# A change to a kernel

A Trainium2 kernel in raw Bass. Each change is traced through the code before it is run; then its result is given, and at the end why.

## The inputs

From the reference program:

~~~python
D_MODEL = 2048
BATCH = 1
SEQ = 256
DEPTH = 2
MIX = D_MODEL
HALF = MIX // 2
HEAD_DIM = 128
N_HEADS = HALF // HEAD_DIM
POOL_WINDOWS = (2, 4, 8, 16)
POOL_GROUPS = len(POOL_WINDOWS)
POOL_GW = HALF // POOL_GROUPS
MOBA_BLOCK = 256
MOBA_TOPK = 3
MOBA_Q_CHUNK = 64
DSA_TOPK_MAX = 256
DSA_IDX_HEADS = 8
DSA_IDX_DIM = 64
DSA_Q_CHUNK = 128
CONV_WIDTH = 31
N_EVEN = (DEPTH + 1) // 2
N_ODD = DEPTH // 2
EVEN_WIDTHS = (HALF, HALF, HALF, HALF, MIX)
EVEN_IN = 4 * HALF + MIX
ODD_WIDTHS = (HALF, HALF, HALF, DSA_IDX_HEADS * DSA_IDX_DIM, DSA_IDX_HEADS, DSA_IDX_DIM, HALF, HALF, MIX)
ODD_IN = 5 * HALF + DSA_IDX_HEADS * DSA_IDX_DIM + DSA_IDX_HEADS + DSA_IDX_DIM + MIX
EPS = 1e-6
NEG_INF = -1e30
kernel_name = 'hybrid_pool_moba_dsa_conformer_trunk'
_drawn_inputs = setup_inputs
def setup_inputs(seed: int = 0) -> dict:
    key = jax.random.key(seed)
    ks = jax.random.split(key, 18)
    f32 = jnp.float32
    def nrm(k, shape, s):
        return jax.random.normal(k, shape, f32) * s
    return {
        'x': nrm(ks[0], (BATCH, SEQ, D_MODEL), 1.0),
        'c': nrm(ks[1], (BATCH, D_MODEL), 1.0),
        'norm_g': 1.0 + nrm(ks[2], (DEPTH, D_MODEL), 0.02),
        'ada_w': nrm(ks[3], (DEPTH, D_MODEL, 3 * D_MODEL), 0.5 * D_MODEL ** -0.5),
        'ada_b': nrm(ks[4], (DEPTH, 3 * D_MODEL), 0.02),
        'w_out': nrm(ks[5], (DEPTH, MIX, D_MODEL), MIX ** -0.5),
        'ev_w_in': nrm(ks[6], (N_EVEN, D_MODEL, EVEN_IN), D_MODEL ** -0.5),
        'pool_w': nrm(ks[7], (N_EVEN, POOL_GROUPS, POOL_GW, POOL_GW), POOL_GW ** -0.5),
        'pool_scale': 1.0 + nrm(ks[8], (N_EVEN, HALF), 0.1),
        'moba_qn': 1.0 + nrm(ks[9], (N_EVEN, HEAD_DIM), 0.02),
        'moba_kn': 1.0 + nrm(ks[10], (N_EVEN, HEAD_DIM), 0.02),
        'od_w_in': nrm(ks[11], (N_ODD, D_MODEL, ODD_IN), D_MODEL ** -0.5),
        'dsa_qn': 1.0 + nrm(ks[12], (N_ODD, HEAD_DIM), 0.02),
        'dsa_kn': 1.0 + nrm(ks[13], (N_ODD, HEAD_DIM), 0.02),
        'conv_w': nrm(ks[14], (N_ODD, CONV_WIDTH, HALF), CONV_WIDTH ** -0.5),
        'conv_b': nrm(ks[15], (N_ODD, HALF), 0.02),
        'conv_ln_g': 1.0 + nrm(ks[16], (N_ODD, HALF), 0.02),
        'conv_ln_b': nrm(ks[17], (N_ODD, HALF), 0.02),
    }
def setup_inputs(seed=0):
    import zlib
    import numpy as np
    out = dict(_drawn_inputs(seed))
    spreads = {}
    factors = {'norm_g': 5.089,
     'ada_b': 2.986,
     'pool_scale': 3.602,
     'moba_qn': 8.0,
     'moba_kn': 8.0,
     'dsa_qn': 8.0,
     'dsa_kn': 8.0,
     'conv_b': 8.0,
     'conv_ln_g': 8.0,
     'conv_ln_b': 8.0}
    for name, (base, spread) in spreads.items():
        noise = np.random.default_rng([zlib.crc32(name.encode()), seed]).standard_normal(out[name].shape)
        drawn = base * np.exp(spread * noise) if base else spread * noise
        out[name] = __import__('jax').numpy.asarray(drawn.astype(out[name].dtype))
    for name, factor in factors.items():
        out[name] = (out[name] * factor).astype(out[name].dtype)
    return out
~~~

## The kernel

This version passes the check below. Parts that the changes do not touch are left out, as marked.

~~~python
from contextlib import ExitStack
import concourse.bass as bass
from concourse import mybir
F32 = mybir.dt.float32
F32R = mybir.dt.float32r
ALU = mybir.AluOpType
ACT = mybir.ActivationFunctionType
AX_X = mybir.AxisListType.X
P = 128
D_MODEL = 2048
SEQ = 256
HALF = D_MODEL // 2
KC = D_MODEL // P
HC = HALF // P
QT = SEQ // P
EPS = 1e-6
BIG = 2.56e32
NEG_INF = -1e30
DSA_SEL = SEQ // 4
IDX_HEADS = 8
IDX_DIM = 64
CONV_WIDTH = 31
PAD = CONV_WIDTH - 1
KEYS = P + SEQ
U0, Q0, V0, G0, O0 = 0, 8, 24, 32, 48
AB1, QI1, KW1, Q1, V1, G1, O1 = 64, 80, 84, 85, 101, 109, 125
N_SLABS = 141
AHEAD = 2
K0, K1 = Q0 + 8, Q1 + 8
PIECE = 1024
UNITS = D_MODEL // P
GROUP = 4
FIRST = 4 * UNITS
PIECES = [("h", 0, 0), ("h", 0, 1), ("h", 0, 2), ("h", 0, 3), ("h", 1, 0), ("h", 1, 1), ("gate", 0, 0),
          ("gate", 0, 1), ("h", 1, 2), ("h", 1, 3), ("gate", 1, 0), ("gate", 1, 1)]
UNIT_RATES = ((10, 34, 2), (34, 37, 1), (37, 38, 2), (38, 43, 1), (43, 44, 2), (44, 46, 1), (46, 57, 2),
              (57, 58, 1), (58, 61, 2), (61, 62, 1), (62, 70, 1), (70, 72, 2), (110, 111, 2), (112, 113, 2), (115, 117, 1), (121, 125, 1), (125, 132, 2))
H_PIECE = {0: (0, 1, 2, 3), 1: (4, 5, 8, 9)}
GATE = {0: 6, 1: 10}
# ... lines 40 to 46 stand in the diff
C_NORM = C_C + KC
C_ADAB = C_NORM + 2 * KC
C_PSC = C_ADAB + len(PIECES) * HC
C_QK = C_PSC + HC
C_CW = C_QK + 4
C_CB = C_CW + HC * CONV_WIDTH
C_LG = C_CB + HC
C_LB = C_LG + HC
N_PAR = C_LB + HC
def shift_col(layer, j):
    return HC * H_PIECE[layer][j // GROUP] + 4 * (j % GROUP // 2) + 2 + j % 2
def units_at(w):
    first = 4 * UNITS
    for w0, w1, rate in UNIT_RATES:
        if w0 <= w < w1:
            return first + rate * (w - w0), rate
        first += rate * (w1 - w0)
    return None, 0
def conv_plan():
    ops = [(2 * m + s, k) for m in range(HC // 2) for k in range(CONV_WIDTH) for s in range(2)]
    plan, n = {}, 0
    for w0, w1, taps in ((72, 86, 7), (86, 94, 8), (94, 98, 3), (98, 101, 8), (101, 102, 4), (102, 104, 7),
                         (104, 106, 4), (106, 110, 6)):
        for w in range(w0, w1):
            plan[w] = ops[n:n + taps]
            assert all(w > max(AB1 + 2 * j + 1, AB1 + WIDE[1] - 1) for j, _ in plan[w])
            n += taps
    assert n >= len(ops)
    return plan
def build(nc, xT, params, pool_w, w_slabs, ada_units, x1_dram, outT):
    ctx = ExitStack()
    with ctx:
        def sb(name, shape, dt=F32):
            return ctx.enter_context(nc.sbuf_tensor(name, shape, dt))
        def sem(name):
            return ctx.enter_context(nc.semaphore(name))
# ... lines 83 to 86 left out
        acc = sb("acc", [P, 2, PIECE])
        hhi = sb("hhi", [P, KC, SEQ], F32R)
        hlo = sb("hlo", [P, KC, SEQ], F32R)
        with ExitStack() as early:
            pre = early.enter_context(nc.sbuf_tensor("pre", [P, RING - 4, PIECE], F32))
        both_g = sb("both_g", [P, KC, 2, SEQ], F32R)
        ghi, glo = both_g[:, :, 0, :], both_g[:, :, 1, :]
        X = sb("X", [P, KC, SEQ])
# ... lines 95 to 106 left out
        ones = sb("ones", [P, P])
# ... lines 108 to 111 left out
        cact = sb("cact", [P, KC])
# ... lines 113 to 118 left out
        nm = sb("nm", [P, 2, QT])
        ls = sb("ls", [P, 2, QT])
        rl = sb("rl", [P, 2, QT])
        m8 = sb("m8", [P, QT, 8])
        wi = sb("wi", [P, QT, IDX_HEADS])
        lnh = sb("lnh", [P, 2 * HC])
        qgain = sb("qgain", [P, 2])
        ksum = sb("ksum", [P, QT, HC])
        rc = sb("rc", [P, 16])
        psum = [ctx.enter_context(nc.psum_tensor(f"bank{i}", [P, 512], F32)) for i in range(8)]
        Z, S, PT, O, M, XB = psum[0:2], psum[2:4], psum[4], psum[5], psum[6], psum[7]
        squares = SP[:, 0, 0:SEQ]
        VX = V[:].rearrange("p a (b t) -> p (a b) t", t=SEQ)
        KT = X[:, HC:2 * HC, :].rearrange("p a t -> p (a t)").rearrange("p (q n) -> p q n", q=QT)
        PW = V[:].rearrange("p a (b c) -> p (a b) c", c=512).rearrange("p g (k n) -> p g k n", k=2)
        poolA, poolB = (t[:].rearrange("p a b -> p (a b)")[:, 0:2 * (SEQ + 16)].rearrange("p (c t) -> p c t", c=2)
                        for t in (SP, PTs))
        par_in, pw_in = sem("par_in"), sem("pw_in")
        x_in = [sem(f"x_in{i}") for i in range(2)]
        raw_in = [sem(f"raw_in{i}") for i in range(4)]
        wide_in = [sem(f"wide_in{i}") for i in range(4)]
        ada_in = [sem(f"ada_in{i}") for i in range(RING)]
        hi_done = sem("hi_done")
        lo_done = sem("lo_done")
        pe_half = sem("pe_half")
        z_free = [sem(f"z_free{i}") for i in range(2)]
        ada_done = sem("ada_done")
# ... lines 146 to 151 stand in the diff
        pool_self = sem("pool_self")
        dve_seq = sem("dve_seq")
        act_seq = sem("act_seq")
        sq_done = sem("sq_done")
        stat_done = sem("stat_done")
        var_ready = sem("var_ready")
        root_done = sem("root_done")
        diag_ready = sem("diag_ready")
        spread = sem("spread")
        rr_ready = sem("rr_ready")
        r_copied = sem("r_copied")
        q_read = sem("q_read")
        s_read = sem("s_read")
        xr_done = sem("xr_done")
        h_done = sem("h_done")
        hhi_done = sem("hhi_done")
        hlo_done = sem("hlo_done")
        qk_stat = sem("qk_stat")
        tanh_done = sem("tanh_done")
        gated = sem("gated")
        ghi_done, glo_done = sem("ghi_done"), sem("glo_done")
        gain_ready = sem("gain_ready")
        xr_in = [sem(f"xr_in{i}") for i in range(4)]
        store = [sem(f"store{i}") for i in range(4)]
        last_store = sem("last_store")
        d_ready, pool_mm, pool_out = sem("d_ready"), sem("pool_mm"), sem("pool_out")
        kdiag, kb_done, kmul = sem("kdiag"), sem("kb_done"), sem("kmul")
# ... lines 179 to 196 left out
        def now(w, t):
            return w if t is None else w + 2 * t
        def unit_slot(n):
            return n % RING if n < FIRST else n % 4
        def unit_uses(n, t):
            uses = n // RING + 1 if n < FIRST else -(-FIRST // RING) + (n - FIRST) // 4 + 1
            return uses if t is None else uses + t
        def unit_at(n):
            slot = unit_slot(n)
            return ada[:, slot, :] if slot < 4 else pre[:, slot - 4, :]
        def half_slot(w, half):
            return (2 * w + half) % 4
        def half_uses(w, half, t):
            n = (2 * (w - UNSPLIT) + half) // 4 + 1
            return n if t is None else n + t
        def x_written(eng, layer, count):
            last = (O0, O1)[layer] + count - 1
            for w in (last - 1, last):
# ... lines 215 to 219 left out
        def bank_uses(w, t):
            return w // 2 if t is None else w // 2 + t
# ... lines 222 to 224 left out
            return home.rearrange("p (k n) -> p k n", n=P)
        def load_wide(eng, i):
            if i >= 4:
                eng.wait_ge(pe_half, wide_done(i - 4))
            eng.dma_start(wide_tiles(i), w_slabs[i:i + 1].rearrange("a p k n -> p (a k) n"))\
               .then_inc(wide_in[i % 4], 16)
        def sums(p, j):
            return M if p < 2 and j >= HC // 2 else O
        def load_slab(eng, w, t):
            for half in range(2):
                slot = half_slot(w, half)
                if w >= UNSPLIT + 2:
                    eng.wait_ge(lo_done, 2 * now(w, t) + half + 1)
                elif not half:
                    eng.wait_ge(pe_half, wide_done(w - 4))
                k0 = K0 if w < V0 else K1
                if k0 <= w < k0 + HC:
                    second = (w - k0) % 2
                    k = 8 * second + 4 * half
                    eng.dma_start(raw[:, slot].rearrange("p (a k) n -> p a (k n)", a=2),
                                  w_slabs[bass.ds(now(w - second, t), 2), :, k:k + 4, :]
                                  .rearrange("a p k n -> p a (k n)")).then_inc(raw_in[slot], 16)
                    continue
                eng.dma_start(raw[:, slot], w_slabs[bass.ds(now(w, t), 1), :, 8 * half:8 * half + 8, :]
                              .rearrange("a p k n -> p (a k) n")).then_inc(raw_in[slot], 16)
        @block.sync
        def _(sp):
# ... lines 252 to 270 stand in the diff
                                 .rearrange("a p n -> p a n")).then_inc(ada_in[unit_slot(unit)], 16)
            load_units(0, 4, None)
            for part in range(2):
                sp.dma_start(X[:, HC * part:HC * (part + 1), :], xT[:, HC * part:HC * (part + 1), :])\
                  .then_inc(x_in[part], 16)
            load_units(4, UNITS - 4, None)
            load_wide(sp, 0)
            load_units(UNITS, 3, None)
            load_wide(sp, 1)
            load_units(UNITS + 3, 4, None)
            load_wide(sp, 2)
            load_units(UNITS + 7, 9, None)
            load_wide(sp, 3)
            for i, first, last in ((4, 0, 3), (5, 3, 8), (6, 8, 11), (7, 11, 13), (8, 13, 16)):
                load_halves(2, first, last)
                load_wide(sp, i)
            for i, first, last in ((9, 0, 8), (10, 8, 12), (11, 12, 16)):
                load_units(3 * UNITS + first, last - first, None)
                load_wide(sp, i)
            def step(w, t):
                load_slab(sp, w + AHEAD, t)
                load_units(*units_at(w), t)
            for w0, w1 in ((10, 14), (14, 22), (22, 34), (34, 48), (48, 62), (62, 72),
                           (72, 91), (91, 99), (99, 110), (110, 125), (125, 131),
                           (131, 132), (132, N_SLABS - AHEAD)):
                if w0 in (10, 34, 48, 62, 110, 131):
                    for w in range(w0, w1):
                        step(w, None)
                else:
                    run(sp, w0, w1, step)
            for j in range(KC - 4, KC):
                w = O1 + j
                sp.wait_ge(z_free[w % 2], w // 2 + 2)
                sp.dma_start(outT[:, j:j + 1, :], X[:, j:j + 1, :]).then_inc(last_store, 16)
            sp.wait_ge(last_store, 4 * 16)
        @block.gpsimd
        def _(pool):
# ... lines 308 to 312 left out
            pool.memset(acc[:, 0, :], 0.0).then_inc(acc_zero, 1)
            pool.memset(acc[:, 1, :], 0.0).then_inc(acc_zero, 1)
            pool.memset(tab[:], 1.0).then_inc(const, 1)
            pool.memset(ones[:], 1.0).then_inc(const, 1)
# ... lines 317 to 327 left out
            def clear(piece):
                pool.wait_ge(mod_sum, piece - 1)
                pool.memset(acc[:, piece % 2, :], 0.0).then_inc(acc_zero, 1)
# ... lines 331 to 338 left out
            def load_x(layer, m):
# ... lines 340 to 343 left out
                elif layer == 0:
# ... lines 345 to 407 left out
        def _(act):
# ... lines 409 to 431 left out
            def full_h(chunks):
                for j in chunks:
                    col = shift_col(0, j)
                    act.wait_ge(xr_done, j + 1)
# ... lines 436 to 439 left out
            def upper_h(layer, chunks):
                for j in chunks:
                    col = shift_col(layer, j)
                    act.wait_ge(xr_done, KC * layer + j + 1)
# ... lines 444 to 476 left out
            def tanh_gate(w, t, g0, layer):
                product(w, t)
                i = KC * layer + now(w, t) - g0
                if t is not None or i >= 2:
# ... lines 481 to 491 left out
            def attend(layer, i):
# ... lines 493 to 509 left out
                if 0 <= i - 2 < HC:
                    a = HC * layer + i - 2
                    act.wait_ge(pv_done, a + 1)
                    act.activation(X[:, i - 2, :], O[:, 0:SEQ], ACT.Copy).then_inc(o_copied, 1)
# ... lines 514 to 616 left out
            def step_ab(w, t):
# ... lines 618 to 620 left out
                if w % 2 == 0:
                    if t is not None or pair > 0:
                        act.wait_ge(u_done, pair if t is None else pair + t)
# ... lines 624 to 703 left out
        def _(pe):
            for b in range(2):
                pe.sem_inc(z_free[b], 1)
            mm = nc.tensor.matmul
            def keep_warm(count, out=PT[:, 0:P]):
                for _ in range(count):
                    mm(out, ones[:], ident[:], start=True, stop=True)
            def slab(w, t, ahi, alo, gated_last=None, between=None):
                out = Z[w % 2][:, 0:SEQ]
                pe.wait_ge(z_free[w % 2], bank_uses(w, t) + 1)
                for half in range(2):
                    s = half_slot(w, half)
                    pe.wait_ge(lo_done, 2 * now(w, t) + half + 1 + 4)
                    for k in range(8):
                        c = 8 * half + k
                        if gated_last is not None and c >= KC - 2:
                            pe.wait_ge(glo_done, gated_last - KC + c + 1)
                        mm(out, whi[:, s, k, :], ahi[:, c, :], start=(c == 0), stop=False)
                        mm(out, whi[:, s, k, :], alo[:, c, :], start=False, stop=False)
                        last = mm(out, wlo[:, s, k, :], ahi[:, c, :], start=False, stop=(c == KC - 1))
                        if between is not None and c < KC - 1:
                            between(c)
                    last.then_inc(pe_half, 1)
            def slab_both(w, t, gated_last=None, between=None):
                out = Z[w % 2]
                pe.wait_ge(z_free[w % 2], bank_uses(w, t) + 1)
                for half in range(2):
                    s = half_slot(w, half)
                    pe.wait_ge(lo_done, 2 * now(w, t) + half + 1 + 4)
                    for k in range(8):
                        c = 8 * half + k
                        if gated_last is not None and c >= KC - 2:
                            pe.wait_ge(glo_done, gated_last - KC + c + 1)
                        if c:
                            mm(out[:, 0:SEQ], wlo[:, s, k, :], ghi[:, c, :], start=False, stop=False,
                               skip_group_check=True)
                        last = mm(out[:], whi[:, s, k, :], flat(both_g[:, c]), start=(c == 0), stop=(c == KC - 1),
                                  skip_group_check=True)
                        if c == 0:
                            mm(out[:, 0:SEQ], wlo[:, s, k, :], ghi[:, c, :], start=False, stop=False,
                               skip_group_check=True)
                        if between is not None and c < KC - 1:
                            between(c)
                    last.then_inc(pe_half, 1)
            def wide_chunk(layer, w0, c):
                count = WIDE[layer]
                pe.wait_ge(hhi_done, KC * layer + c + 1)
                for s in range(count):
                    half, k = (count * c + s) // 8, (count * c + s) % 8
                    slot = half_slot(w0, half)
                    if s == 0 or k == 0:
                        pe.wait_ge(lo_done, 2 * w0 + half + 1 + 4)
                    mm(wide(s), whi[:, slot, k, :], hhi[:, c, :], start=(c == 0 and s % 2 == 0), stop=False,
                       skip_group_check=True)
                    mm(wide(s), wlo[:, slot, k, :], hhi[:, c, :], start=False, stop=False, skip_group_check=True)
                pe.wait_ge(hlo_done, KC * layer + c + 1)
                for s in range(count):
                    half, k = (count * c + s) // 8, (count * c + s) % 8
                    last = mm(wide(s), whi[:, half_slot(w0, half), k, :], hlo[:, c, :], start=False,
# ... lines 763 to 771 stand in the diff
                    last = mm(wide(s), wide_tiles(i)[:, k, :], X[:, c, :], start=(c == 0 and s % 2 == 0),
                              stop=(c == KC - 1), skip_group_check=True)
                    if k % 8 == 7:
                        last.then_inc(pe_half, 1)
            def slab_h(w, t):
                slab(w, t, hhi, hlo)
            def slab_g(w, t):
                slab(w, t, ghi, glo)
            def by_token(bank, chunk, first, last):
                for q in range(QT):
                    ins = mm(bank[:, q:q + 1], chunk[:, q * P:(q + 1) * P], ones[:, 0:1],
                             start=(first and q == 0), stop=last, skip_group_check=True)
                return ins
            def x_stat(i, runtime=None):
                pe.wait_ge(sq_done, (i if runtime is None else runtime) + 1)
                by_token(M, T[:, i % 2, :], i % KC == 0, i % KC == KC - 1).then_inc(stat_done, 1)
            def spread_token(i):
                pe.wait_ge(diag_ready, i + 1)
                for q in range(QT):
                    ins = mm(XB[:, q * P:(q + 1) * P], ones[:], KD[:, q, :], start=True, stop=True)
                ins.then_inc(spread, 1)
            def reduce_part(p, j, half=False):
                if j == 0 and not half:
                    pe.wait_ge(ada_done, UNITS * (p + 1) + 4)
                    if p >= 1:
                        pe.wait_ge(mod_done, p)
                    if p >= 6:
                        pe.wait_ge(o_copied, HC if p < 10 else 2 * HC)
                ins = mm(sums(p, j)[:, j:j + 1], acc[:, p % 2, j * P:(j + 1) * P], ones[:, 0:1], start=True, stop=True)
                if j == HC - 1:
                    ins.then_inc(mod_sum, 1)
                return ins
            def reduce_piece(p):
                for j in range(HC):
                    reduce_part(p, j)
            def with_piece(p):
                return lambda c: c < HC and reduce_part(p, c)
            def qk_stats(w, t, q0):
                pe.wait_ge(z_free[w % 2], bank_uses(w, t) + 2)
                for q in range(QT):
                    ins = mm(M[:, bass.ds(q * KC + now(w, t) - q0, 1)], T[:, w % 2, q * P:(q + 1) * P],
                             ones[:, 0:1], start=True, stop=True)
                ins.then_inc(qk_stat, 1)
            def pool_product(g):
# ... lines 816 to 820 left out
                for o in range(2):
                    for k in range(2):
                        ins = mm(PT[:, o * SEQ:(o + 1) * SEQ], PW[:, g, k, o * P:(o + 1) * P],
                                 Y[:, 2 * g + k, :], start=(k == 0), stop=(k == 1))
                ins.then_inc(pool_mm, 1)
            def slab_v(w, v0, keys=False):
# ... lines 827 to 831 left out
                for half in range(2):
                    s = half_slot(w, half)
                    pe.wait_ge(lo_done, 2 * w + half + 1 + 4)
                    for k in range(4):
# ... lines 836 to 840 left out
                        for q in range(QT):
# ... lines 842 to 844 left out
                            mm(out, hhi[:, c, tokens], upper, start=(c == 0 and q == 0), stop=False,
                               skip_group_check=True)
                            mm(out, hlo[:, c, tokens], upper, start=False, stop=False, skip_group_check=True)
                            last = mm(out, hhi[:, c, tokens], lower, start=False, stop=(c == KC - 1),
                                      skip_group_check=True)
                    last.then_inc(pe_half, 1)
            def attend(layer, v0, w):
                i = w - v0 - 3
                if 0 <= i + 1 < HC:
# ... lines 854 to 857 left out
                    for q in range(QT):
                        ins = nc.tensor.transpose(M[:, q * P:(q + 1) * P], KD[:, q, :], ident[:])
                    ins.then_inc(kb_done, 1)
                if 0 <= i < HC:
# ... lines 862 to 868 left out
                    mm(S[a % 2][:, 0:P], X[:, i, 0:P], keys[:, 0, :], start=True, stop=True)
                    mm(S[a % 2][:, P:KEYS].rearrange("p (a n) -> p a n", a=2), X[:, i, P:SEQ], keys,
# ... lines 871 to 878 left out
                        pe.wait_ge(pool_out, HC)
                    for keys in range(0, KEYS, P):
                        ins = nc.tensor.transpose(PT[:, keys:keys + P], SP[:, a % 2, keys:keys + P], ident[:])
                    ins.then_inc(pt_done, 1)
                if 0 <= i - 2 < HC:
                    a, h = HC * layer + i - 2, i - 2
                    pe.wait_ge(pt_copied, a + 1)
                    b = (v0 + h // 2) % 2
                    pe.wait_ge(z_free[b], (v0 + 1 - b) // 2 + 1 + 2 * (h // 4 + 1))
                    pe.wait_ge(mod_done, 6 if layer == 0 else 10)
                    if a:
                        pe.wait_ge(o_copied, a)
                    mm(O[:, 0:SEQ], V[:, 0, h * P:(h + 1) * P], PTs[:, a % 2, 0:SEQ], start=True, stop=False)
                    mm(O[:, P:SEQ], V[:, 1, h * P:(h + 1) * P], PTs[:, a % 2, SEQ:KEYS],
                       start=False, stop=True).then_inc(pv_done, 1)
            def logits(hh):
                c, p0 = hh // 2, IDX_DIM * (hh % 2)
                keys = KW if p0 == 0 else KI
                if hh == 0:
                    pe.wait_ge(z_free[KW1 % 2], KW1 // 2 + 2)
                    pe.wait_ge(s_read, 8)
                if hh == 1:
                    pe.wait_ge(ki_in, 16)
                if hh >= 2:
                    pe.wait_ge(relu, hh - 1)
                mm(S[hh % 2][:, 0:P], QI[p0:p0 + IDX_DIM, c, 0:P], keys[p0:p0 + IDX_DIM, 0:P],
                   start=True, stop=True)
# ... lines 906 to 947 stand in the diff
                def step(w, t):
                    slab_h(w, t)
                    qk_stats(w - 1, t, q0)
                return step
            slab_h(12, None)
            for i in range(4):
                pe.wait_ge(q_read, i + 1)
                for q in range(QT):
                    ins = mm(M[:, q * KC + i:q * KC + i + 1], (T, SG)[i // 2][:, i % 2, q * P:(q + 1) * P],
                             ones[:, 0:1], start=True, stop=True)
                ins.then_inc(qk_stat, 1)
            slab_h(13, None)
            qk_stats(12, None, Q0)
            slab_stat(Q0)(14, None)
            pool_product(0)
            slab_stat(Q0)(15, None)
            for w in range(K0, V0):
                slab_v(w, K0, keys=True)
                if w == K0:
                    qk_stats(w - 1, None, Q0)
                if w < K0 + 2:
                    pool_product(w - K0 + 1)
                if w == 20:
                    reduce_piece(4)
            for w in range(V0, G0 + 5):
                if w == V0 + 4:
                    reduce_piece(5)
# ... lines 975 to 982 left out
            slab(42, None, hhi, hlo, between=with_piece(6))
# ... lines 984 to 987 left out
            slab(50, None, ghi, glo, between=with_piece(7))
            run(pe, 51, AB1, slab_g)
            pe.wait_ge(stat_done, 2 * KC - 2)
            by_token(M, squares, True, False)
            x_stat(2 * KC - 2)
            for j in range(4):
                reduce_part(8, j)
            x_stat(2 * KC - 1)
            for j in range(4, HC):
                reduce_part(8, j)
            keep_warm(4)
            spread_token(1)
            keep_warm(6)
            pe.wait_ge(s_added, HC)
            for c in range(KC):
                if c == 2 * GROUP:
# ... lines 1004 to 1020 left out
            for w in range(V1, 117):
                if w < G1:
                    slab_v(w, V1)
                elif w == 113:
                    pe.wait_ge(ln_sq, 1)
                    slab(w, None, hhi, hlo, between=lambda c: c < HC and
# ... lines 1027 to 1031 left out
                if w == 110:
                    pe.wait_ge(conv_seq, N_TAPS)
                    for j in range(HC):
                        ins = mm(XB[:, 0:SEQ], ones[:], Y[:, j, :], start=(j == 0), stop=(j == HC - 1))
                    ins.then_inc(mean_mm, 1)
                if w == 114:
                    spread_token(2)
            run(pe, 117, 124, slab_h)
            slab(124, None, hhi, hlo, between=with_piece(10))
            pe.wait_ge(glo_done, 2 * KC - 2)
            slab_both(125, None, 2 * KC)
            run(pe, 126, 133, slab_both)
            slab_both(133, None, between=with_piece(11))
            run(pe, 134, N_SLABS, slab_both)
        @block.vector
        def _(dve):
            n = [0]
            def seq(ins):
                n[0] += 1
                ins.then_inc(dve_seq, 1)
            def settle():
                dve.wait_ge(dve_seq, n[0])
            def lo(w, t, halves=(0, 1)):
                for half in halves:
                    s = half_slot(w, half)
                    dve.wait_ge(hi_done, 2 * now(w, t) + half + 1)
                    dve.tensor_tensor(wlo[:, s], raw[:, s], whi[:, s].bitcast(F32), ALU.subtract)\
                        .then_inc(lo_done, 1)
            def add_units(first, count, t):
                for u in range(count):
                    unit = first + u if t is None else first + u + 4 * t
# ... lines 1063 to 1069 stand in the diff
                first, count = units_at(w)
                if count:
                    if t is None and first % UNITS == 0:
                        dve.wait_ge(acc_zero, first // UNITS + 1)
                    add_units(first, count, t)
            def half_units(first, count):
                for unit in range(first, first + count):
                    u, p, half = unit % UNITS, unit // UNITS, PIECE // 2
                    out = acc[:, p % 2, PIECE // 2 * (u // 8):PIECE // 2 * (u // 8 + 1)]
                    k = 2 * (u % 8)
                    dve.wait_ge(ada_in[unit_slot(unit)], 16 * unit_uses(unit, None))
                    dve.wait_ge(ada_done, unit + 4)
                    seq(dve.scalar_tensor_tensor(out, unit_at(unit)[:, 0:half], cact[:, k:k + 1], out,
                                                 ALU.mult, ALU.add))
                    settle()
                    dve.scalar_tensor_tensor(out, unit_at(unit)[:, half:], cact[:, k + 1:k + 2], out,
                                             ALU.mult, ALU.add).then_inc(ada_done, 1)
            def keep_cols(p, c0, c1):
                return dve.tensor_tensor(mod[:, p * HC + c0:p * HC + c1], sums(p, c0)[:, c0:c1],
                                         par[:, C_ADAB + p * HC + c0:C_ADAB + p * HC + c1], ALU.add)
            def keep_piece(p, first=0):
                dve.wait_ge(mod_sum, p + 1)
                keep_cols(p, first, HC).then_inc(mod_done, 1)
            def gain_cols(layer, g, h0, h1):
                p, j = H_PIECE[layer][g], GROUP * g + 2 * h0
                col = C_NORM + KC * layer + j
                scales = mod[:, p * HC + 4 * h0:p * HC + 4 * h1].rearrange("p (h c) -> p h c", c=4)[:, :, 0:2]
# ... lines 1097 to 1099 left out
            def make_gain(layer, g, h0=0):
                dve.wait_ge(mod_done, H_PIECE[layer][g] + 1)
                gain_cols(layer, g, h0, 2).then_inc(gain_ready, 1)
            def rsqrt(i, cols, src, count, keys=None):
                a, s, r, y = (st[:, k, 0:cols] for k in (0, 1, 2, 3))
                if keys is not None:
# ... lines 1106 to 1124 left out
            def norm_x(layer, j):
                if layer or j % GROUP >= 2:
                    dve.wait_ge(gain_ready, 4 * layer + j // GROUP + 1)
# ... lines 1128 to 1130 left out
                dve.scalar_tensor_tensor(X[:, j, :], X[:, j, :], hgain[:, j:j + 1], factors,
                                         ALU.mult, ALU.mult).then_inc(xr_done, 1)
            def lower_h(layer, j):
                col = shift_col(layer, j)
                dve.wait_ge(xr_done, KC * layer + j + 1)
                dve.wait_ge(hhi_done, KC * layer + j + 1)
                if layer == 0:
                    dve.tensor_tensor(hlo[:, j, :], X[:, j, :], hhi[:, j, :].bitcast(F32), ALU.subtract)\
                       .then_inc(hlo_done, 1)
                    return
                dve.scalar_tensor_tensor(hlo[:, j, :], X[:, j, :], mod[:, col:col + 1],
                                         hhi[:, j, :].bitcast(F32), ALU.add, ALU.subtract).then_inc(hlo_done, 1)
            def make_h(layer, chunks, lead=2):
                for i in range(len(chunks) + lead):
                    if i < len(chunks):
                        norm_x(layer, chunks[i])
                    if i >= lead:
                        lower_h(layer, chunks[i - lead])
            def gate(w, t, g0, layer):
# ... lines 1150 to 1156 left out
                if src is X and t is None:
# ... lines 1158 to 1167 left out
            def add_x(w, t, o0, layer):
# ... lines 1169 to 1172 left out
                seg = seg if t is None else seg + 2 * t
# ... lines 1174 to 1208 left out
            def attend(layer, i):
                if 0 <= i + 1 < HC:
                    a = HC * layer + i + 1
                    dve.wait_ge(kb_done, a + 1)
                    dve.tensor_scalar(KT[:, :, (i + 1) * P:(i + 2) * P],
                                      M[:, 0:SEQ].rearrange("p (q n) -> p q n", q=QT),
# ... lines 1215 to 1260 left out
                                                par[:, C_CB + j:C_CB + j + 1], ALU.mult, ALU.add)
                    else:
                        dve.wait_ge(conv_seq, taps[0] - 1)
                        ins = dve.scalar_tensor_tensor(Y[:, j, :], U[:, j, k:k + SEQ], par[:, wcol:wcol + 1],
                                                       Y[:, j, :], ALU.mult, ALU.add)
                    ins.then_inc(conv_seq, 1)
                    taps[0] += 1
            dve.wait_ge(cexp, 1)
            seq(dve.tensor_scalar(ctmp[:], ctmp[:], 1.0, None, ALU.add))
            settle()
            seq(dve.reciprocal(ctmp[:], ctmp[:]))
            settle()
            seq(dve.tensor_tensor(cact[:], ctmp[:], par[:, C_C:C_C + KC], ALU.mult))
            dve.wait_ge(const, 5)
            seq(dve.reciprocal(rc[:], rc[:]))
            settle()
            def first_half(p):
                dve.wait_ge(half_sum, p + 1)
                seq(keep_cols(p, 0, 4))
                settle()
                seq(gain_cols(0, p, 0, 1))
                settle()
                norm_x(0, GROUP * p)
                norm_x(0, GROUP * p + 1)
            def second_half(p):
                keep_piece(p, first=4)
                make_gain(0, p, h0=1)
# ... lines 1288 to 1324 stand in the diff
                lo(w + AHEAD, t, (1,))
            plain(10, None)
            plain(11, None)
            plain(12, None)
            dve.wait_ge(z_free[0], WIDE[0] // 2 + 1)
            pool_branch(0)
            plain(13, None)
            dve.wait_ge(z_free[1], WIDE[0] // 2 + 1)
            pool_branch(1)
            run(dve, 14, 16, plain)
            plain(16, None)
            dve.wait_ge(s_read, 4)
            pool_branch(2)
            plain(17, None)
            pool_branch(3)
            dve.wait_ge(acc_zero, 6)
            run(dve, 18, 20, plain)
            run(dve, 20, 22, plain)
            keep_piece(4)
            run(dve, 22, V0, plain)
            def attention_step(w, v0, g0, layer, more=None):
                i = w - v0 - 3
                lo(w + AHEAD, None, (0,))
                divide(layer, i - 1)
                if w == v0:
                    dve.wait_ge(qk_stat, HC * (layer + 1))
                    for b in range(2):
                        dve.wait_ge(z_free[b], (v0 + 1 - b) // 2 + 1)
                    rsqrt(2 * layer + 1, 2 * KC, M[:, 0:2 * KC], P, ksum[:])
                    dve.sem_inc(rr_ready, 1)
                attend(layer, i)
                units(w, None)
# ... lines 1357 to 1375 left out
            def step_o(o0, layer):
                def step(w, t):
                    last = w + AHEAD >= N_SLABS
                    if not last:
                        lo(w + AHEAD, t, (0,))
                    units(w, t)
                    add_x(w, t, o0, layer)
                    if not last:
# ... lines 1384 to 1386 left out
            dve.wait_ge(mod_done, GATE[0] + 1)
# ... lines 1388 to 1396 left out
            dve.wait_ge(mod_done, GATE[0] + 2)
# ... lines 1398 to 1411 left out
            rsqrt(2, QT, M[:, 0:QT], D_MODEL)
# ... lines 1413 to 1418 left out
            units(63, None)
            units(64, None)
            make_h(1, range(4, 8))
            lo(66, None)
            units(65, None)
            lo(67, None)
            units(66, None)
# ... lines 1426 to 1429 left out
            units(67, None)
# ... lines 1431 to 1433 left out
            units(68, None)
            make_h(1, range(14, 16))
            units(69, None)
# ... lines 1437 to 1441 left out
            for w in (71, 72):
                lo(w, None)
                units(w - 1, None)
# ... lines 1445 to 1521 left out
            for half in range(2):
# ... lines 1523 to 1529 left out
                dve.wait_ge(mod_done, GATE[1] + half + 1)
# ... lines 1531 to 1539 left out
def kernel(**inputs):
# ... lines 1541 to 1550 left out
    at = 3 * HALF
    qi = od[:, at:at + IDX_HEADS * IDX_DIM]
    at += IDX_HEADS * IDX_DIM
    wi, ki = od[:, at:at + IDX_HEADS], od[:, at + IDX_HEADS:at + IDX_HEADS + IDX_DIM]
    at += IDX_HEADS + IDX_DIM
    ga, gb, g = od[:, at:at + HALF], od[:, at + HALF:at + 2 * HALF], od[:, at + 2 * HALF:]
# ... lines 1557 to 1563 left out
    def wide(first):
        return first.transpose(2, 0, 1, 3).reshape(len(first), KC, P, P).transpose(0, 2, 1, 3)
# ... lines 1566 to 1568 left out
    def piece(a, kind, layer, n):
# ... lines 1570 to 1572 left out
        for at in (GROUP * P * n, GROUP * P * n + 2 * P):
            parts += [a[layer][..., D_MODEL + at:D_MODEL + at + 2 * P], a[layer][..., at:at + 2 * P]]
        return np.concatenate(parts, axis=-1)
    def two_rows(units):
        return units.reshape(UNITS // 2, 2, P, 2, PIECE // 2).transpose(3, 0, 2, 1, 4).reshape(UNITS, P, PIECE)
    pieces = [piece(inputs["ada_w"], *which).reshape(UNITS, P, PIECE) for which in PIECES]
# ... lines 1579 to 1602 left out
~~~

## The check

Each version is built for the chip and then run in the instruction-level simulator with its race detector on. The run must end, and the outputs must be finite and agree with the reference within bounds. A version can fail by a data race, a semaphore race, a deadlock, NaN or inf, wrong values, a read of memory that it has not written, or a refusal by the build. The simulator fills memory that was never written with NaN and refuses most reads of bytes that still belong to an earlier tile.

## Change 1, to the kernel above

~~~diff
--- before.py
+++ after.py
@@ -40,7 +40,10 @@
 WIDE = (12, 8)
 UNSPLIT = WIDE[0]
 RING = 12
+ON_PE = (9, 11, 13, 15, 31)
 TILES = KC
+def added(unit):
+    return unit if unit >= UNITS else sum(u not in ON_PE for u in range(unit))
 def wide_done(i):
     return 2 * (i + 1) + 4
 C_C = 0
@@ -146,6 +149,7 @@
         acc_zero = sem("acc_zero")
         mod_sum = sem("mod_sum")
         half_sum = sem("half_sum")
+        pe_added = sem("pe_added")
         mod_done = sem("mod_done")
         cexp = sem("cexp")
         const = sem("const")
@@ -252,19 +256,25 @@
             sp.sem_inc(lo_done, 4 + 2 * UNSPLIT)
             sp.sem_inc(ada_done, 4)
             sp.dma_start(par[:], params).then_inc(par_in, 16)
+            def slot_free(unit):
+                last = unit - RING
+                if last in ON_PE:
+                    sp.wait_ge(pe_added, ON_PE.index(last) + 1)
+                elif last >= 0:
+                    sp.wait_ge(ada_done, added(last) + 5)
             def load_units(n, count, t):
                 for u in range(count):
                     unit = n + u if t is None else n + u + 4 * t
                     if n >= FIRST:
                         sp.wait_ge(ada_done, unit + 1)
-                    elif unit >= RING:
-                        sp.wait_ge(ada_done, unit - RING + 5)
+                    else:
+                        slot_free(unit)
                     sp.dma_start(unit_at(n + u), ada_units[bass.ds(unit, 1)].rearrange("a p n -> p (a n)"))\
                       .then_inc(ada_in[unit_slot(n + u)], 16)
             def load_halves(p, first, last):
                 for n in range(first, last):
                     unit, half, u = UNITS * p + n, n // 8, n % 8
-                    sp.wait_ge(ada_done, unit - RING + 5)
+                    slot_free(unit)
                     sp.dma_start(unit_at(unit).rearrange("p (a n) -> p a n", a=2),
                                  ada_units[UNITS * p + 2 * u:UNITS * p + 2 * u + 2, :,
                                            PIECE // 2 * half:PIECE // 2 * (half + 1)]
@@ -763,9 +773,11 @@
                               stop=(c == KC - 1), skip_group_check=True)
                     if k == 7:
                         last.then_inc(pe_half, 1)
-            def unsplit_chunk(c):
+            def unsplit_chunk(c, at=None, between=None):
                 pe.wait_ge(h_done, c + 1)
                 for s in range(WIDE[0]):
+                    if s == at:
+                        between()
                     i, k = (WIDE[0] * c + s) // TILES, (WIDE[0] * c + s) % TILES
                     if s == 0 or k == 0:
                         pe.wait_ge(wide_in[i % 4], 16 * (i // 4 + 1))
@@ -906,42 +918,58 @@
                 mm(S[hh % 2][:, P:KEYS], QI[p0:p0 + IDX_DIM, c, P:SEQ], keys[p0:p0 + IDX_DIM, :],
                    start=True, stop=True).then_inc(logit, 1)
             pe.wait_ge(const, 3)
-            for i in range(KC):
-                x_stat(i)
-            spread_token(0)
-            def warm_until(units, last):
-                for u in range(units, last + 1):
-                    pe.wait_ge(ada_done, u + 4)
-                    keep_warm(4, O[:, SEQ:SEQ + P])
-            halved = (2, 3)
+            def add_unit(unit):
+                p, k = unit // UNITS, unit % UNITS
+                pe.wait_ge(ada_in[unit_slot(unit)], 16 * unit_uses(unit, None))
+                first = not any(UNITS * p <= u < unit for u in ON_PE)
+                for j in range(HC):
+                    ins = mm(sums(p, j)[:, j:j + 1], unit_at(unit)[:, j * P:(j + 1) * P], cact[:, k:k + 1],
+                             start=first and j % (HC // 2) == 0, stop=False, skip_group_check=True)
+                ins.then_inc(pe_added, 1)
+            def reduce_whole(p):
+                units = [u for u in ON_PE if u // UNITS == p]
+                pe.wait_ge(ada_done, UNITS * (p + 1) - len(units) + 4)
+                for j in range(HC):
+                    ins = mm(sums(p, j)[:, j:j + 1], acc[:, p % 2, j * P:(j + 1) * P], ones[:, 0:1],
+                             start=False, stop=True, skip_group_check=True)
+                    if j == 0:
+                        ins.then_inc(ada_done, len(units))
+                    if j == HC // 2 - 1:
+                        ins.then_inc(half_sum, 1)
+                ins.then_inc(mod_sum, 1)
+                pe.wait_ge(xr_done, GROUP * p + 1)
+                keep_warm(3, O[:, SEQ:SEQ + P])
             def reduce_half(p, half):
-                pe.wait_ge(ada_done, UNITS * p + 8 * (half + 1) + 4 if p in halved else UNITS * (p + 1) + 4)
-                if not half and p:
+                pe.wait_ge(ada_done, UNITS * p + 8 * (half + 1) + 4)
+                if not half:
                     pe.wait_ge(mod_done, p)
                 for j in range(4 * half, 4 * half + 4):
                     ins = reduce_part(p, j, half=True)
                 if not half:
                     ins.then_inc(half_sum, 1)
-            for c in range(12):
-                p = c // GROUP
-                if c % GROUP == 0 and p not in halved:
-                    if p:
-                        warm_until(UNITS + 13, UNITS + 15)
-                    else:
-                        warm_until(11, 15)
-                    reduce_half(p, 0)
-                    reduce_half(p, 1)
-                if c % GROUP == GROUP - 1 and p + 1 in halved:
-                    reduce_half(p + 1, 0)
-                if c % GROUP == 1 and p in halved:
-                    reduce_half(p, 1)
+            keep_warm(30, O[:, SEQ:SEQ + P])
+            for i in range(KC):
+                x_stat(i)
+            keep_warm(8, O[:, SEQ:SEQ + P])
+            spread_token(0)
+            for unit in (9, 11, 13, 15):
+                add_unit(unit)
+            reduce_whole(0)
+            for c in range(4):
                 unsplit_chunk(c)
+            pe.wait_ge(mod_done, 1)
+            add_unit(31)
+            reduce_whole(1)
+            unsplit_chunk(4)
+            unsplit_chunk(5)
+            unsplit_chunk(6)
+            unsplit_chunk(7, 7, lambda: reduce_half(2, 0))
+            unsplit_chunk(8)
+            unsplit_chunk(9, 7, lambda: reduce_half(2, 1))
+            unsplit_chunk(10)
+            unsplit_chunk(11, 7, lambda: reduce_half(3, 0))
             unsplit_chunk(12)
-            unsplit_chunk(13)
-            pe.wait_ge(ada_done, UNITS * 4 + 4)
-            for j in range(4, HC):
-                reduce_part(3, j)
-            keep_warm(6, M[:, 0:P])
+            unsplit_chunk(13, 9, lambda: reduce_half(3, 1))
             unsplit_chunk(14)
             unsplit_chunk(15)
             def slab_stat(q0):
@@ -1063,7 +1091,7 @@
                     p = first // UNITS
                     k = unit - UNITS * p
                     dve.wait_ge(ada_in[unit_slot(first + u)], 16 * unit_uses(first + u, t))
-                    dve.wait_ge(ada_done, unit + 4)
+                    dve.wait_ge(ada_done, (unit if t is not None else added(unit)) + 4)
                     dve.scalar_tensor_tensor(acc[:, p % 2, :], unit_at(first + u), cact[:, bass.ds(k, 1)],
                                              acc[:, p % 2, :], ALU.mult, ALU.add).then_inc(ada_done, 1)
             def units(w, t):
@@ -1288,37 +1316,35 @@
                 norm_x(0, GROUP * p + 2)
                 norm_x(0, GROUP * p + 3)
             dve.wait_ge(acc_zero, 1)
-            add_units(0, 11, None)
+            add_units(0, 8, None)
             dve.wait_ge(stat_done, KC)
             rsqrt(0, QT, M[:, 0:QT], D_MODEL)
             token_diag()
-            add_units(11, 5, None)
+            for unit in range(8, UNITS):
+                if unit not in ON_PE:
+                    add_units(unit, 1, None)
             dve.wait_ge(r_copied, 1)
             first_half(0)
             second_half(0)
             dve.wait_ge(acc_zero, 2)
-            add_units(UNITS, 16, None)
+            add_units(UNITS, 15, None)
             dve.wait_ge(acc_zero, 3)
             first_half(1)
             second_half(1)
-            half_units(2 * UNITS, 8)
-            half_units(2 * UNITS + 8, 1)
+            half_units(32, 8)
+            half_units(40, 3)
             first_half(2)
-            half_units(2 * UNITS + 9, 7)
+            half_units(43, 5)
             dve.wait_ge(acc_zero, 4)
             half_units(48, 1)
             second_half(2)
             half_units(49, 7)
             half_units(56, 1)
-            for j in range(6):
-                lower_h(0, j)
             first_half(3)
             half_units(57, 7)
             second_half(3)
-            for j in range(6, 14):
+            for j in range(KC):
                 lower_h(0, j)
-            lower_h(0, 14)
-            lower_h(0, 15)
             def plain(w, t):
                 lo(w + AHEAD, t, (0,))
                 units(w, t)
~~~

### Trace

1. The hunks in order.
 - Constants: `ON_PE = (9, 11, 13, 15, 31)` and `added(unit)`.
 - New semaphore `pe_added`.
 - SP: `slot_free` replaces the ring wait in `load_units` and `load_halves` (slots of `ada`/`pre`; `ada_done`, `pe_added`).
 - PE: `unsplit_chunk` gains a hook `between`, run at tile `at`.
 - PE: `add_unit` and `reduce_whole` (banks O and M, `cact`, `acc`, `ada_done`, `half_sum`, `mod_sum`). `reduce_half` is simplified, more `keep_warm` runs on O, and the schedule of chunks is new.
 - DVE: `add_units` waits on `added(unit) + 4`.
 - DVE: units on PE are skipped, half units are regrouped, and `lower_h` moves to the end.

2. The `ada_done` count for piece 0. SP gives 4. DVE runs `add_units(0, 8)`, then 8, 10, 12, 14.
 - Unit 7 waits 11. Unit 8: added(8)=8, waits 12, meets 12.
 - Unit 10: added=9, waits 13, meets 13. Unit 12: added=10, waits 14, meets 14. Unit 14: added=11, waits 15, meets 15.
 - The end value is 16. `reduce_whole(0)` waits 16-4+4=16, then `ins.then_inc(ada_done, len(units))` makes 20. Unit 16 waits 16+4=20.
 - Piece 1: units 16..30 give 35. `reduce_whole(1)` waits 32-1+4=35 and makes 36. `half_units(32, 8)` waits 36. All agree.

3. Can DVE and PE increments of `ada_done` mix? After unit 14, DVE enters `first_half(0)`, which waits `half_sum` 1, attached to j=3. That matmul is after the j=0 matmul that adds 4, and the Trainium skill's TensorE page has MATMULs completing in program order. DVE adds nothing more before that. The same holds for piece 1 with `half_sum` 2. PE itself adds only after its wait for all DVE additions. Every threshold is met by one fixed history.

4. Is an increment of 4 on a matmul accepted? Printed code has `sp.sem_inc(ada_done, 4)` with a larger amount, but matmuls elsewhere use 1. The Trainium skill's overview says that compute semaphores increment by 1, set against 16 for DMA; whether that forbids a larger amount is not decided by a printed line. A residual risk of refusal remains.

5. Slots. Unit 12: last=0, waits 0+5=5, unit 0 done. Unit 21: last=9, `pe_added` 1. Unit 22: last=10, waits added(10)+5=14, exactly after unit 10. Unit 24: waits 15; unit 26: waits 16. Units 23, 25, 27 wait `pe_added` 2, 3, 4. Unit 28: last=16, waits 21. Unit 43: last=31, `pe_added` 5. The increment sits on the last of eight matmuls, so all eight have read the slot. `ada_in` waits on PE: unit 9 16, unit 15 (slot 3, second use) 32, unit 31 (slot 7, third use) 48. Each refill is behind its reader.

6. `cact` on PE: who orders its write? DVE writes it, then `seq(dve.reciprocal(rc[:], rc[:]))` and `settle()` wait for all of them. `token_diag` comes later, and PE passes `pe.wait_ge(diag_ready, i + 1)` in `spread_token(0)` before `add_unit(9)`. Ordered. Shapes match the old form: `unit_at` slice [128,128] fp32 stationary, `cact[:, k:k+1]` moving, one PSUM column out. The value is the sum over partitions of unit times cact, the same as `acc` against `ones`.

7. Accumulation bits. `start=first and j % (HC // 2) == 0` is true for j=0 (O) and j=4 (M) in unit 9 only. The Trainium skill's PSUM page says that the first matmul clears the bits of the whole bank and that later ones overwrite where a bit is clear. Columns 1..3 and 5..7 thus overwrite, units 11, 13, 15 add, and `reduce_whole` adds `acc` with `start=False`. Nothing else writes O or M between. For piece 1 only unit 31 has `first`. Right in both.

8. Bank conflicts on M and O.
 - M: `rsqrt(0, QT, M[:, 0:QT], ...)` reads before `token_diag`, and PE writes M after `diag_ready`. Closed.
 - O: DVE reads columns 0..3 in `first_half(p)` while PE writes j=4..7 into M, a different bank. `keep_warm(3, O...)` waits `xr_done` 4p+1, after `keep_cols`, `settle` and `norm_x`. Closed.
 - `add_unit(31)` writes both after `mod_done` 1, which follows `keep_piece(0, first=4)` reading M.

9. Halves of pieces 2 and 3, all in O.
 - `reduce_half(2, 0)` waits `mod_done` 2.
 - `reduce_half(2, 1)` has no `mod_done` wait. Could it meet DVE reading columns 0:4? It runs inside chunk 9 after `h_done` 10. By the printed `full_h` wait on `xr_done`, that needs `norm_x(0, 9)`, which is after the settled read.
 - `reduce_half(3, 0)` waits `mod_done` 3. `reduce_half(3, 1)` is inside chunk 13, after norm 13. Safe.
 - `half_sum` goes 1, 2, 3, 4, and `mod_sum` comes from j=7 in `reduce_part`.

10. Deadlock, early part. SP issues units 0..15, wide 0, 16..18, wide 1, 19..22, wide 2, 23..31, wide 3. Unit 21 needs `add_unit(9)`, which needs only stats and unit 9. Units 28..31 need DVE units 16..19, which follow `second_half(0)`. Chunks 0..3 use tiles 0..47, wide 0..2, issued before unit 23. `add_unit(31)` needs slot 7, freed by unit 19. Chunk 4 uses wide 3. No cycle.

11. Deadlock, late part.
 - Units 32..42 precede wide 6, which needs wide 2 done (chunk 3). Chunk 7 (tiles 84..95, wide 5) runs `reduce_half(2, 0)` on 44, needing units 32..39. DVE then does 40..42 and `first_half(2)` for chunk 8.
 - Chunk 9 (wide 6, 7) waits 52 at s=7: units 43..47. Unit 43 needs `pe_added` 5 and 45..47 follow wide 7, which needs wide 3 done in chunk 5.
 - Unit 48 follows wide 8 (wide 4 done in chunk 6), then `second_half(2)` serves chunk 10. Chunk 11 waits 60, units to 55, issued before wide 9.
 - Unit 56 follows wide 9 (wide 5 done at the end of chunk 7), then `first_half(3)` serves chunk 12. Chunk 13 waits 68: units 60..63 follow wide 10, which needs wide 6 done in chunk 9. Wide 11 needs wide 7 done in chunk 10. It runs through.

12. Pool: `clear` of piece 2 waits `mod_sum` 1 and of piece 3 waits 2; both are still given after PE has read `acc`. The DVE waits on `acc_zero` 3 and 4 stand before the half units that use them, and the half units cover 32..63 once each.

13. `lower_h` delayed: unsplit chunks read X and wait only `h_done`, so none waits on `hlo_done`. Running it for all 16 after `second_half(3)` keeps its own waits on `xr_done` and `hhi_done`. No cycle appears.

14. `keep_warm(30, ...)` now reads `ident` right after `const` 3. The writer of `ident` stands in omitted lines. PE's printed sequence has only this `const` wait for `ident`, and `ones` is the second increment, so the third is plausibly `ident`; this cannot be confirmed.

15. Weighing: the counts, slots, accumulation bits and issue order all close. The riskiest new access is the PE accumulation into O and M beside the DVE reads, closed by the `diag_ready` wait in `spread_token(0)` and by `pe.wait_ge(mod_done, 1)` before `add_unit(31)`. Left over are the increment of 4 and the hidden `ident` count, neither a shown fault. The forecast is a pass.

Verdict before the run: it passes the check (chance of passing: 80 in 100).

### Result

The version passed the check. It also gave the right result on a Trainium2 chip.

## Why change 1 passed

A near version failed with a data race:

~~~text
PsumBankConflict: PSUM bank conflict (core 0): PE WRITE(bank6) and the earlier DVE READ(bank6) both use PSUM bank 6, partitions 0-31, and nothing orders them: the earlier instruction is DVE instruction #13 and engine PE is only synchronized with DVE instructions through #12.
Prior Instruction I-8563 : DVE TensorScalarPtr wait:S[stat_done]>=16 out=[dt.float32@st_set:[[160, 128], [1, 2]]] in=[dt.float32@bank6_set:[[512, 128], [1, 2]], 0.00048828125, 0.000001] op0=AluOpType.mult reverse0=False op1=AluOpType.add reverse1=False apply_transpose=False is_tensor_scalar_addr=False is_scalar_tensor_tensor=False is_tensor_tensor_scan=False negate_second_output=False  update:S[var_ready]++1
[cut]
~~~

From that version to this one:

~~~diff
--- before.py
+++ after.py
@@ -951,9 +951,7 @@
             for i in range(KC):
                 x_stat(i)
-            keep_warm(4, O[:, SEQ:SEQ + P])
-            pe.wait_ge(ada_done, 8 + 4)
-            add_unit(9)
+            keep_warm(8, O[:, SEQ:SEQ + P])
             spread_token(0)
-            for unit in (11, 13, 15):
+            for unit in (9, 11, 13, 15):
                 add_unit(unit)
             reduce_whole(0)
~~~

The riskiest new access is `add_unit(9)`. Its matmuls for j = 4 to 7 go to `M` (`psum[6]`), because `sums(p, j)` returns `M` for `p < 2`. DVE still needs `M[:, 0:QT]` for `rsqrt(0, QT, M[:, 0:QT], D_MODEL)`.

`spread_token(0)` keeps it right: it waits `diag_ready` 1, which follows `token_diag`, itself after `rsqrt`. All four units come after that call.

The near version issued `add_unit(9)` before `spread_token(0)`, behind `pe.wait_ge(ada_done, 8 + 4)` and its own `ada_in` wait, neither of which follows the `rsqrt` read. Four DVE setup operations plus eight units make twelve instructions. This matches the message: PE "only synchronized with DVE instructions through #12", while #13 reads bank6 and updates `var_ready`. The PE side is only given as a bank6 write; it must be one of the j = 4 to 7 matmuls of `add_unit(9)`, the only PE writes to `M` between the `ada_done` wait and `spread_token(0)`.

The columns differ (0 and 1 against 4 to 7), but that does not help. The deciding rule is in the message and in the Trainium skill's PSUM page: two engines must not touch one bank and quadrant at the same time, whatever the columns.

Later reuse of `M` by `add_unit(31)` waits `mod_done` 1, after `keep_piece(0, first=4)`. The transferred `ada_done` count also closes: 16 + 4 = 20 for piece 0, and 35 + 1 = 36 for piece 1.

The trace in hindsight. The forecast was right. Step 8 decided it: the `rsqrt` read of `M` precedes `diag_ready`, and PE's next write to `M` after the `x_stat` matmuls comes only afterwards, which is exactly the order that the near version lost.

Step 13 is false in "wait only `h_done`": `unsplit_chunk` also waits on `wide_in`. Its conclusion stands, since neither wait is on `hlo_done`. Step 10 is short in "needs only stats and unit 9": `add_unit(9)` also stands behind `diag_ready` 1, which DVE reaches only after units 0 to 7. Those are issued before unit 9, so there is still no cycle. The other recounted thresholds, slots and tile numbers agree with the code.

Step 4's doubt about an increment of 4 on a matmul is settled: it built, passed, and ran right on the chip. Step 14 guessed that `const` 3 covers `ident`, whose writer is left out; the simulator reported no fault there. Step 9 rested partly on left-out lines of `full_h`.

To carry over. When matmuls are moved earlier into a PSUM bank that also holds a statistic, check that PE has waited for an event after the other engine's read of that bank; a wait on an earlier count of the same engine, or disjoint columns, does not order the two.
